# A change to a kernel

A Trainium2 kernel in Tile. Each change is traced through the code before it is run; then its result is given, and at the end why.

## The inputs

From the reference program:

~~~python
D_MODEL = 2048
BATCH = 1
SEQ = 512
DEPTH = 1
RNN_WIDTH = D_MODEL
RNN_BLOCKS = 16
CONV_WIDTH = 4
RG_C = 8.0
N_HEADS = 16
HEAD_DIM = D_MODEL // N_HEADS
KV_RANK = 512
IDX_HEADS = 16
IDX_DIM = 64
TOPK_MAX = 256
Q_BLOCK = 128
PEER_HEADS = 8
PEER_KEYS = 128
PEER_EXPERTS = PEER_KEYS * PEER_KEYS
PEER_QDIM = 256
PEER_TOPK = 16
PEER_CHUNK = 128
EPS = 1e-6
SPLITS = (RNN_WIDTH, N_HEADS * HEAD_DIM, KV_RANK, IDX_HEADS * IDX_DIM, IDX_DIM, IDX_HEADS, D_MODEL, D_MODEL)
IN_WIDTH = sum(SPLITS)
kernel_name = "hybrid_rglru_dsa_peer"
_drawn_inputs = setup_inputs
def setup_inputs(seed: int = 0) -> dict:
    key = jax.random.key(seed)
    ks = jax.random.split(key, 24)
    f32 = jnp.float32
    nrm = lambda k, shape, scale: jax.random.normal(k, shape, f32) * scale
    gain = lambda k, shape: 1.0 + 0.05 * jax.random.normal(k, shape, f32)
    bw = RNN_WIDTH // RNN_BLOCKS
    a_c = jax.random.uniform(ks[9], (DEPTH, RNN_WIDTH), f32, 0.9, 0.999)
    a = a_c ** (1.0 / RG_C)
    rg_lambda = jnp.log(a) - jnp.log1p(-a)
    return {
        "x": nrm(ks[0], (BATCH, SEQ, D_MODEL), 1.0),
        "norm_mix_g": gain(ks[1], (DEPTH, D_MODEL)),
        "w_in": nrm(ks[2], (DEPTH, D_MODEL, IN_WIDTH), D_MODEL ** -0.5),
        "conv_w": nrm(ks[3], (DEPTH, CONV_WIDTH, RNN_WIDTH), CONV_WIDTH ** -0.5),
        "conv_b": nrm(ks[4], (DEPTH, RNN_WIDTH), 0.02),
        "rg_wa": nrm(ks[5], (DEPTH, RNN_BLOCKS, bw, bw), bw ** -0.5),
        "rg_ba": nrm(ks[6], (DEPTH, RNN_WIDTH), 0.1),
        "rg_wx": nrm(ks[7], (DEPTH, RNN_BLOCKS, bw, bw), bw ** -0.5),
        "rg_bx": nrm(ks[8], (DEPTH, RNN_WIDTH), 0.1),
        "rg_lambda": rg_lambda,
        "kv_norm_g": gain(ks[10], (DEPTH, KV_RANK)),
        "w_uk": nrm(ks[11], (DEPTH, N_HEADS, KV_RANK, HEAD_DIM), KV_RANK ** -0.5),
        "w_uv": nrm(ks[12], (DEPTH, N_HEADS, KV_RANK, HEAD_DIM), KV_RANK ** -0.5),
        "idx_ln_g": gain(ks[13], (DEPTH, IDX_DIM)),
        "idx_ln_b": nrm(ks[14], (DEPTH, IDX_DIM), 0.02),
        "w_o": nrm(ks[15], (DEPTH, D_MODEL, D_MODEL), D_MODEL ** -0.5),
        "norm_ffn_g": gain(ks[16], (DEPTH, D_MODEL)),
        "peer_wq": nrm(ks[17], (DEPTH, D_MODEL, PEER_HEADS * PEER_QDIM), D_MODEL ** -0.5),
        "peer_keys1": nrm(ks[18], (DEPTH, PEER_KEYS, PEER_QDIM // 2), (PEER_QDIM // 2) ** -0.5),
        "peer_keys2": nrm(ks[19], (DEPTH, PEER_KEYS, PEER_QDIM // 2), (PEER_QDIM // 2) ** -0.5),
        "peer_u": nrm(ks[20], (DEPTH, PEER_EXPERTS, D_MODEL), D_MODEL ** -0.5),
        "peer_v": nrm(ks[21], (DEPTH, PEER_EXPERTS, D_MODEL), PEER_HEADS ** -0.5),
        "norm_final_g": gain(ks[22], (D_MODEL,)),
    }
def setup_inputs(seed=0):
    import zlib
    import numpy as np
    out = dict(_drawn_inputs(seed))
    spreads = {}
    factors = {'rg_ba': 3.35, 'kv_norm_g': 3.354, 'idx_ln_g': 2.763, 'idx_ln_b': 4.143, 'rg_bx': 4.19}
    for name, (base, spread) in spreads.items():
        noise = np.random.default_rng([zlib.crc32(name.encode()), seed]).standard_normal(out[name].shape)
        drawn = base * np.exp(spread * noise) if base else spread * noise
        out[name] = __import__('jax').numpy.asarray(drawn.astype(out[name].dtype))
    for name, factor in factors.items():
        out[name] = (out[name] * factor).astype(out[name].dtype)
    return out
~~~

## The kernel

This version passes the check below. Parts that the changes do not touch are left out, as marked.

~~~python
from collections import deque
from contextlib import ExitStack
import concourse.bass as bass
import concourse.tile as tile
from concourse import mybir
from concourse.masks import make_identity
F32 = mybir.dt.float32
F32R = mybir.dt.float32r
U32 = mybir.dt.uint32
BF16 = mybir.dt.bfloat16
AF = mybir.ActivationFunctionType
OP = mybir.AluOpType
AX = mybir.AxisListType
S = 512
# ... lines 15 to 23 stand in the diff
E_CONST = 2.718281828459045
BLOCKS = ((0, 0, 1, 16), (16, 1, 3, 8), (40, 4, 4, 4), (56, 8, 8, 1))
def bcast_row(ap, n):
    return bass.AP(tensor=ap.tensor, offset=ap.offset, ap=[[0, 128], [1, n]])
class Pieces:
    def __init__(self, nc, raws, parts, plan, split, load_ahead, split_ahead):
        self.nc, self.raws, self.parts, self.plan, self.split = nc, raws, parts, plan, split
        self.la, self.sa = load_ahead, split_ahead
        self.raw, self.out = {}, {}
        self.loaded = self.done = self.cur = 0
        self.after = {}
        self.extra = None
    def load_to(self, n):
# ... lines 37 to 43 stand in the diff
            for f in self.after.pop(self.loaded, ()):
                f()
            self.loaded += 1
    def split_to(self, n):
        while self.done < min(n, len(self.plan)):
            self.load_to(self.done + 1)
            r, w = self.raw.pop(self.done)
            hi = self.parts.tile([128, 1024], F32R, name="whi")
            lo = self.parts.tile([128, 1024], F32R, name="wlo")
            self.split(hi[:, :w], lo[:, :w], r[:, :w], self.plan[self.done][2])
            self.out[self.done] = (hi, lo)
            self.done += 1
    def next(self, key, ahead=None):
        assert self.plan[self.cur][0] == key, (self.plan[self.cur][0], key)
        i = self.cur
        self.cur += 1
        self.load_to(i + 1)
        self.split_to(i + 1 + (self.sa if ahead is None else ahead))
        self.load_to(i + 1 + self.la)
        return self.out.pop(i)
def program(tc, a, out):
# ... lines 65 to 67 left out
    def pool(stack, name, bufs=1, **kw):
        return stack.enter_context(tc.tile_pool(name=name, bufs=bufs, reuse_waits="tile", **kw))
# ... lines 70 to 72 left out
    big2 = pool(wide, "big2", side="right")
    raws = pool(root, "raws", 3)
# ... lines 75 to 84 left out
        (lo_eng or nc.vector).tensor_tensor(out=lo, in0=src, in1=hi.bitcast(F32), op=OP.subtract)
    plan = []
    V, G = nc.vector, nc.gpsimd
    for kp in range(KT):
        plan.append((("nat", kp), a["wnat"][:, kp], V))
    def plan_col(name, c, eng=V):
        for hf in range(2):
            plan.append(((name, c, hf), a[name][c, hf], eng))
    for c in range(40):
        plan_col("wt", c)
    for hd in range(16):
        plan_col("wt", 40 + 2 * hd)
        if hd % 2 == 0:
            for j in range(2):
                plan.append((("wukv", hd // 2, j), a["wukv"][hd // 2, j], V))
        plan_col("wt", 41 + 2 * hd)
    for n in range(4):
        for kp in range(8):
# ... lines 103 to 112 stand in the diff
        i0 = max(i for k, i in order if k == "u") + 1
        order += [("u", i) for i in range(i0, min(i0 + n, 128))]
    for kind, i in order:
        if kind == "u":
            for hf in range(2):
                plan.append((("u", i, hf), a["ut"][i, hf], G if i < GT0 else V))
        else:
            for pc in range(KT):
                plan.append((("v", i, pc), a["vt"][i, pc], V))
    W = Pieces(nc, raws, parts, plan, split, 5, 2)
    bg = deque()
    def step(n):
        if callable(n):
            n()
            return
        for _ in range(min(n, len(bg))):
            bg.popleft()()
    def flush():
# ... lines 131 to 135 left out
    def col_tile(name, c, xh, xl, p=None, fill=1, t0=0, mid=None):
        p = acc() if p is None else p
        for hf in range(2):
            whi, wlo = W.next((name, c, hf))
            for j in range(8):
                k = hf * 8 + j
                cs = slice(j * 128, (j + 1) * 128)
# ... lines 143 to 147 left out
    ident = consts.tile([128, 128], F32, name="ident")
    half = consts.tile([128, 1], F32, name="half")
    def rstd(v_out, ss, n, scale):
        nc.vector.tensor_scalar(v_out, ss, scale, EPS, op0=OP.mult, op1=OP.add)
        nc.gpsimd.tensor_tensor(out=v_out, in0=v_out, in1=half.to_broadcast([128, n]), op=OP.pow)
    def to_T(nat, th, tl, t, psum=tmp):
        for q in range(KT // 4):
            p = psum()
            for j in range(4):
                k = q * 4 + j
                nc.tensor.transpose(p[:, j * 128:(j + 1) * 128], nat[:, k * 128:(k + 1) * 128], ident)
            sl = (slice(None), slice(q * 4, q * 4 + 4), slice(t * 128, (t + 1) * 128))
            split(th[sl], tl[sl], p.rearrange("p (k t) -> p k t", k=4))
    xg = big.tile([128, KT, S], F32, name="xg", tag="M")
    xn = big2.tile([128, NT, D], F32, name="xn", tag="Tl")
    fst = ExitStack()
    fp = pool(fst, "fp")
    st = ExitStack()
    ixp = pool(st, "ixp")
    nat = pool(st, "nat")
    st0 = ExitStack()
    np_ = pool(st0, "norm", 3)
    H = {}
    rs = nat.tile([128, NT], F32, name="rs")
    gT = nat.tile([128, KT], F32, name="gmT")
    dr0 = pool(st, "dr0", space=bass.MemoryType.DRAM)
# ... lines 174 to 180 left out
    W.after = {0: [load_xt(1, 2)], 1: [load_xt(2, 4)], 2: [load_xt(4, 6), load_xn(0)], 3: [load_xn(1)],
               4: [load_xt(6, 8)], 5: [load_xn(2)], 6: [load_xt(8, 10)], 7: [load_xn(3)], 8: [load_xt(10, 12)],
               10: [load_xt(12, 14)], 11: [load_xt(14, 16)]}
    W.load_to(1)
    make_identity(nc, ident)
    nc.vector.memset(half, -0.5)
# ... lines 187 to 191 left out
    X = {}
# ... lines 193 to 195 left out
    def x_piece(k):
# ... lines 197 to 199 left out
        X[k] = xh, xl
    def x_stat(t):
        nc.scalar.activation(xn[:, t], xn[:, t], AF.Square, accum_out=rs[:, t:t + 1])
    def x_rstd():
        rsB = X["rs"] = nat.tile([128, S], F32, name="rsB", tag="zr")
        rstd(rs, rs, NT, 1.0 / D)
        nc.sync.dma_start(rsd.rearrange("(t p) -> p t", p=128), rs)
        nc.sync.dma_start(rsB, bass.AP(tensor=rsd.tensor, offset=rsd.offset, ap=[[0, 128], [1, S]]))
    def h_scale(k):
        if 0 <= k < KT:
            nc.vector.tensor_tensor(out=xg[:, k], in0=xg[:, k], in1=X["rs"], op=OP.mult)
# ... lines 211 to 226 left out
    W.split_to(1)
    x_gain(1)
    x_piece(1)
    W.split_to(2)
# ... lines 231 to 237 left out
    def load_consts():
        nc.sync.dma_start(kvg, bcast_row(a["kvg"], 512))
        nc.sync.dma_start(ig, bcast_row(a["idxg"], 64))
        nc.sync.dma_start(ib, bcast_row(a["idxb"], 64))
        nc.sync.dma_start(chan, a["chan"])
    W.after[13] = [load_consts]
    CW, CB, BA, BX, LAM = 0, 4, 5, 6, 7
# ... lines 245 to 248 left out
    def softplus0():
# ... lines 250 to 253 left out
        nc.gpsimd.tensor_tensor(out=lt[:, 1], in0=ebase.to_broadcast([128, 16]), in1=lt[:, 0], op=OP.pow)
    def softplus1():
        nc.vector.tensor_scalar(lt[:, 2], lt[:, 1], 2.0, None, op0=OP.add)
# ... lines 257 to 260 left out
        for k in range(8, -1, -1):
            nc.gpsimd.tensor_mul(lt[:, 4], lt[:, 4], lt[:, 3])
            nc.gpsimd.tensor_scalar(lt[:, 4], lt[:, 4], 1.0 / (2 * k + 1), None, op0=OP.add)
        nc.gpsimd.tensor_mul(lt[:, 4], lt[:, 4], lt[:, 2])
    def softplus2():
        nc.vector.tensor_scalar(lt[:, 5], chan[:, LAM], -1.0, 0.0, op0=OP.mult, op1=OP.max)
        nc.vector.scalar_tensor_tensor(sp[:, 0], lt[:, 4], 2.0, lt[:, 5], op0=OP.mult, op1=OP.add)
# ... lines 268 to 275 left out
    def nat_mm(kp, t, w):
        sl = slice(t * 128, (t + 1) * 128)
        for j in range(2):
            c = slice(j * 296, (j + 1) * 296)
            mm3(pk[t][j][:, :296], X[kp][0][:, sl], X[kp][1][:, sl], w[0][:, c], w[1][:, c], kp == 0, kp == KT - 1)
    HP0 = 9
    for kp in range(KT - 1):
        w = W.next(("nat", kp))
# ... lines 284 to 300 left out
    w14, w15 = w, W.next(("nat", KT - 1))
    for t in range(NT):
        nat_mm(KT - 2, t, w14)
        nat_mm(KT - 1, t, w15)
        nc.scalar.activation(nts[:, t, :296], pk[t][0][:, :296], AF.Copy, scale=rs[:, t:t + 1])
# ... lines 306 to 315 left out
    def kv_sq():
        nc.vector.tensor_scalar(wi, nts[:, :, 576:592], 2.0 ** -5, None, op0=OP.mult)
        nc.vector.tensor_reduce(out=ns[:, 1], in_=KI, axis=AX.X, op=OP.add)
        sq = nat.tile([128, 512], F32, name="sq")
        for t in range(NT):
            nc.scalar.activation(sq, CN[:, t], AF.Square, accum_out=ns[:, 0, t:t + 1])
        nc.vector.tensor_scalar(ns[:, 1], ns[:, 1], -1.0 / 64, None, op0=OP.mult)
        nc.vector.tensor_tensor(out=KI, in0=KI, in1=ns[:, 1, :, None].to_broadcast(B64), op=OP.add)
        nc.vector.tensor_tensor(out=k2[:, :, 1], in0=KI, in1=KI, op=OP.mult)
        nc.vector.tensor_reduce(out=ns[:, 2], in_=k2[:, :, 1], axis=AX.X, op=OP.add)
        rstd(ns[:, 2], ns[:, 2], NT, 1.0 / 64)
        rstd(ns[:, 0], ns[:, 0], NT, 1.0 / 512)
    def kv_ln():
        nc.vector.tensor_tensor(out=KI, in0=KI, in1=ns[:, 2, :, None].to_broadcast(B64), op=OP.mult)
        nc.vector.tensor_tensor(out=KI, in0=KI, in1=ig[:, None, :].to_broadcast(B64), op=OP.mult)
        for j in range(2):
            nc.vector.tensor_tensor(out=k2[:, :, j], in0=KI, in1=ib[:, None, :].to_broadcast(B64), op=OP.add)
# ... lines 333 to 335 left out
    def kv_T(t):
        sl = slice(t * 128, (t + 1) * 128)
        p = tmp()
        for j in range(4):
            nc.tensor.transpose(p[:, j * 128:(j + 1) * 128], CN[:, t, j * 128:(j + 1) * 128], ident)
        split(cTh[:, :, sl], cTl[:, :, sl], p.rearrange("p (k t) -> p k t", k=4))
        p2 = tmp()
        nc.tensor.transpose(p2[:, :128], k2[:, t].rearrange("p a d -> p (a d)"), ident)
        nc.scalar.copy(kH[:, sl], p2[:, :128])
        for e, r in enumerate((slice(0, 64), slice(64, 128))):
            nc.vector.tensor_tensor(out=kL[e][r, sl], in0=p2[r, :128], in1=kH[r, sl].bitcast(F32), op=OP.subtract)
    def scores(c, q):
        for i in range(1, NT):
            sl = slice((i - 1) * 128, i * 128)
            n = (i + 1) * 128
            for e in range(2):
# ... lines 352 to 355 left out
                r = ixp.tile([128, S], F32, name="r", bufs=2)
# ... lines 357 to 359 left out
                else:
                    nc.vector.scalar_tensor_tensor(mask[i], r[:, :n], wi[:, i, hd:hd + 1], mask[i],
                                                   op0=OP.mult, op1=OP.add)
    bg.extend([lambda: None, kv_sq, lambda: (kv_ln(), kv_rms()), lambda: (kv_T(0), kv_T(1)),
               lambda: (kv_T(2), kv_T(3))])
    wait = deque()
    for c in range(8):
        p = col_tile("wt", c, hTh, hTl, fill=1, t0=128)
        q = [ixp.tile([128, S - 128], F32R, name=f"qi{e}", bufs=3) for e in range(2)]
        ql = ixp.tile([128, S - 128], F32R, name="qil", bufs=2)
        h0, h1 = slice(0, 64), slice(64, 128)
# ... lines 371 to 376 left out
        if len(wait) > 1 or c > 2:
            scores(*wait.popleft())
        wait.append((c, q))
# ... lines 380 to 396 left out
    sel = deque([select] + [top8] * 16 + [selected])
    RP = {}
    def rt(name, w=S, dt=F32, bufs=1):
        return RP["p"].tile([128, w], dt, name=name, bufs=bufs)
    def rnn_in(n, pxr):
# ... lines 402 to 407 left out
        xc = rt("xc", bufs=2)
        nc.scalar.activation(xc, xb[:, 1:1 + S], AF.Identity, bias=chan[:, CB, n:n + 1],
                             scale=chan[:, CW, n:n + 1])
        for i in range(1, 4):
            nc.vector.scalar_tensor_tensor(xc, xb[:, 1 + i:1 + i + S], chan[:, CW + i, n:n + 1], xc,
                                           op0=OP.mult, op1=OP.add)
# ... lines 414 to 418 left out
    def rnn_gates(n, xc, xch, xcl, gwh, gwl, pgr):
# ... lines 420 to 424 left out
        def s1():
            nc.scalar.activation(thr, pr, AF.Tanh, bias=hb[:, 0, n:n + 1], scale=0.5)
            nc.scalar.activation(thi, pi, AF.Tanh, bias=hb[:, 1, n:n + 1], scale=0.5)
            nc.scalar.activation(thg, pgr, AF.Tanh, scale=0.5)
        def s2():
            nc.scalar.activation(e, thr, AF.Exp, bias=sp[:, 2, n:n + 1], scale=sp[:, 2, n:n + 1])
            nc.scalar.activation(T, thr, AF.Tanh, bias=sp[:, 1, n:n + 1], scale=sp[:, 1, n:n + 1])
            nc.vector.scalar_tensor_tensor(u, thi, 1.0, xc, op0=OP.add, op1=OP.mult)
            nc.vector.tensor_scalar(e, e, 0.5, 0.5, op0=OP.mult, op1=OP.add)
        def s3():
            nc.vector.scalar_tensor_tensor(av, T, 1.0, e, op0=OP.add, op1=OP.mult)
            nc.vector.scalar_tensor_tensor(av, av, 2.0, e, op0=OP.subtract, op1=OP.mult)
            nc.scalar.activation(T, T, AF.Sqrt)
        def s4():
            nc.vector.scalar_tensor_tensor(T, T, -1.0, av, op0=OP.mult, op1=OP.mult)
            nc.vector.tensor_scalar(av, av, -2.0, -1.0, op0=OP.mult, op1=OP.add)
            nc.vector.tensor_mul(u, u, T)
            nc.vector.tensor_tensor_scan(out=h, data0=av, data1=u, initial=0.0, op0=OP.mult, op1=OP.add)
            nc.vector.scalar_tensor_tensor(mixed[:, n], thg, 1.0, h, op0=OP.add, op1=OP.mult)
        bg.extend([s1, s2, s3, s4])
    pend = None
    for n in range(16):
        pxr = col_tile("wt", 8 + 2 * n, hTh, hTl, fill=1)
        if n == 0:
            while wait:
                scores(*wait.popleft())
            st.close()
# ... lines 452 to 459 left out
        for _ in range(2):
            if sel:
                bg.append(sel.popleft())
# ... lines 463 to 465 left out
    def qk_softmax(hd, qh, ql, kh, kl):
# ... lines 467 to 469 left out
        for i in range(NT):
            n = (i + 1) * 128
            m = max(n, 256)
            sl = slice(i * 128, (i + 1) * 128)
            pl = acc() if e and i < 2 else tmp()
            mm3(pl[:, :m], qh[:, sl], ql[:, sl], kh[:, e, :m], kl[:, e, :m], True, True)
            P = ap_.tile([128, n], F32, name=f"P{i}")
            sm = ap_.tile([128, 3], F32, name="sm", bufs=4)
            nc.vector.tensor_tensor_reduce(out=P, in0=pl[:, :n], in1=mask[i], scale=-(128 ** -0.5),
                                           scalar=3e38, op0=OP.add, op1=OP.min, accum_out=sm[:, 0:1])
            nc.scalar.activation(P, P, AF.Exp, bias=sm[:, 0:1], scale=-1.0, accum_out=sm[:, 1:2])
            Ps.append(P)
            SM.append(sm)
# ... lines 483 to 487 left out
    def p_T(Ps):
        PTh, PTl = AP_["PT"]
        for i in range(NT):
            n = (i + 1) * 128
            pt = tmp()
            for k in range(i + 1):
                nc.tensor.transpose(pt[:, k * 128:(k + 1) * 128], Ps[i][:, k * 128:(k + 1) * 128], ident)
# ... lines 495 to 497 left out
            split(dst(PTh), dst(PTl), pt[:, :n].rearrange("p (k q) -> p k q", q=128))
    def o_T(hd, vh, vl, thg):
# ... lines 500 to 502 left out
        for k in range(4):
            q0 = min(k * 128, 256)
            cs = slice(k * 384 + q0, k * 384 + S)
            vs = slice(e * 128, (e + 1) * 128)
            mm3(po[:, q0:], vh[:, k, vs], vl[:, k, vs], PTh[:, cs], PTl[:, cs], k == 0, k == 3)
        nc.vector.scalar_tensor_tensor(thg, thg, 1.0, po, op0=OP.add, op1=OP.mult)
        nc.gpsimd.tensor_tensor(out=mixed[:, hd], in0=mixed[:, hd], in1=thg, op=OP.add)
    last = None
    for hd in range(16):
        p = col_tile("wt", 40 + 2 * hd, hTh, hTl, fill=3)
        if hd == 0:
            while sel:
                bg.append(sel.popleft())
            flush()
            st2.close()
            st = ExitStack()
            ap_ = AP_["p"] = pool(st, "ap")
# ... lines 520 to 529 left out
        if hd % 2 == 0:
            ukh, ukl = W.next(("wukv", hd // 2, 0))
            kh = ap_.tile([128, 2, S], F32R, name="kh")
            kl = ap_.tile([128, 2, S], F32R, name="kl")
            for e in range(2):
                p = acc()
                for c in range(4):
                    cs = slice(c * 256 + e * 128, c * 256 + e * 128 + 128)
# ... lines 538 to 542 left out
            uvh, uvl = W.next(("wukv", hd // 2, 1))
            vh = ap_.tile([128, 4, 256], F32R, name="vh")
            vl = ap_.tile([128, 4, 256], F32R, name="vl")
            for t2 in range(2):
                p = acc()
                for t in range(2):
                    sl = slice((t2 * 2 + t) * 128, (t2 * 2 + t + 1) * 128)
                    for c in range(4):
                        cs = slice(c * 256, c * 256 + 256)
# ... lines 552 to 557 left out
        pg = col_tile("wt", 41 + 2 * hd, hTh, hTl, fill=3)
        thg = ap_.tile([128, S], F32, name="athg", bufs=2)
        nc.scalar.activation(thg, pg, AF.Tanh, scale=0.5)
        last = ((hd, vh, vl), Ps, thg)
    p_T(last[1])
    mTh = big2.tile([128, KT, S], F32R, name="mTh", tag="Th")
    mTl = big2.tile([128, KT, S], F32R, name="mTl", tag="Tl")
    for k in range(2):
        split(mTh[:, k], mTl[:, k], mixed[:, k])
    o_T(*last[0], last[2])
    for k in range(2, KT):
        split(mTh[:, k], mTl[:, k], mixed[:, k])
    st.close()
    fst.close()
    pe = ExitStack()
    dp = pool(pe, "dp")
    h2g = dp.tile([128, D], F32, name="h2g")
    ss = dp.tile([128, NT, 4], F32, name="ss2")
# ... lines 576 to 586 stand in the diff
    gf = xp.tile([128, D], F32, name="gf", bufs=1)
    nc.gpsimd.dma_start(gf, bcast_row(a["gffn"], D))
    rs4 = dp.tile([128, NT], F32, name="rs4")
    def h2_rstd(t):
        rs = rs4[:, t:t + 1]
        nc.gpsimd.tensor_scalar(rs, ss[:, t, 3:], 1.0 / D, rs, op0=OP.mult, op1=OP.add)
        nc.gpsimd.tensor_tensor(out=rs, in0=rs, in1=half, op=OP.pow)
    for t in range(NT):
        H[t] = h2g if t == 0 else xp.tile([128, D], F32, name="h2n", bufs=3)
    def h2_nat(t):
        a1, a2, a3 = slice(0, 1024), slice(1024, 1536), slice(1536, 2048)
        nc.scalar.activation(H[t][:, a1], H[t][:, a1], AF.Copy, scale=rs4[:, t:t + 1])
        nc.vector.tensor_scalar(H[t][:, a2], H[t][:, a2], rs4[:, t:t + 1], None, op0=OP.mult)
# ... lines 600 to 607 stand in the diff
        XS = []
        for t in range(NT):
            xs = xp.tile([128, 512], F32, name="xs")
            nc.sync.dma_start(xs, a["x"][t * 128:(t + 1) * 128, ns])
            XS.append(xs)
        def wo_mm(t, kp, whi, wlo):
            sl = slice(t * 128, (t + 1) * 128)
            for j in range(2):
                k = kp * 2 + j
                c = slice(j * 512, (j + 1) * 512)
                mm3(pa[t], mTh[:, k, sl], mTl[:, k, sl], whi[:, c], wlo[:, c], k == 0, k == KT - 1)
        def x1_out(t):
            X1[t] = x1A[:, ns] if t == 0 else xp.tile([128, 512], F32, name="x1t")
            nc.vector.scalar_tensor_tensor(X1[t], pa[t], 0.5, XS[t], op0=OP.mult, op1=OP.add)
            nc.scalar.activation(XS[t], X1[t], AF.Square, accum_out=ss[:, t, n:n + 1])
            if t:
                nc.gpsimd.dma_start(x1d[(t - 1) * 128:t * 128, ns], X1[t])
        late_ = 2 if n == 3 else 0
        for kp in range(8 - late_):
            w = W.next(("wo", n, kp))
            for t in range(NT):
                wo_mm(t, kp, *w)
        if late_:
            h2h, h2l = mTh, mTl
            ws = [W.next(("wo", n, 8 - late_ + j), 2 - j) for j in range(late_)]
            for t in range(NT):
# ... lines 634 to 637 left out
                if t >= 2:
                    to_T(H.pop(t - 2), h2h, h2l, t - 2, acc)
                h2_nat(t)
        else:
            for t in range(NT):
                x1_out(t)
            for t in range(NT):
                nc.vector.tensor_tensor(out=H[t][:, ns], in0=X1[t], in1=gf[:, ns], op=OP.mult)
        if n == 2:
            nc.vector.tensor_reduce(out=rs4, in_=ss[:, :, :3], axis=AX.X, op=OP.add)
            nc.vector.tensor_scalar(rs4, rs4, 1.0 / D, EPS, op0=OP.mult, op1=OP.add)
    p0 = acc()
    w0 = [W.next(("wq", 0, hf), 1 - hf) for hf in range(2)]
    def wq0(t0):
        for k in range(KT):
            cs = slice(k % 8 * 128, k % 8 * 128 + 128)
            mm3(p0[:, t0:t0 + 256], w0[k // 8][0][:, cs], w0[k // 8][1][:, cs], h2h[:, k, t0:t0 + 256],
                h2l[:, k, t0:t0 + 256], k == 0, k == KT - 1)
    to_T(H.pop(2), h2h, h2l, 2)
    wq0(0)
    to_T(H.pop(3), h2h, h2l, 3)
    W.split_to(W.cur + 1)
    wq0(256)
    xsp.close()
    NLO = 8192 // ND - KT
    hc = pool(pe, "hc")
    h2m = big.tile([128, 8192], F32R, name="h2m", tag="M")
    h2r = hc.tile([128, KT - NLO, ND], F32R, name="h2r")
    h2v = h2m[:, :(KT + NLO) * ND].rearrange("p (k t) -> p k t", t=ND)
    def dense(k):
# ... lines 668 to 675 stand in the diff
    rowno = kx.tile([128, 16, 16], BF16, name="rowno")
    nc.gpsimd.iota(rowno, pattern=[[1, 16], [0, 16]], base=0, channel_multiplier=0,
                   allow_small_or_imprecise_dtypes=True)
    iota = kx.tile([128, 128], F32, name="iota")
    nc.gpsimd.iota(iota, pattern=[[1, 128]], base=0, channel_multiplier=0, allow_small_or_imprecise_dtypes=True)
    idx = kx.tile([128, 2, NT, 8, 16], F32, name="idx")
    ga = kx.tile([128, NT, 8, 16], F32, name="ga")
    tk = pool(tks, "tk")
    bgb = deque()
    def wq_fill():
        for _ in range(4):
            if bg:
                bg.popleft()()
            if bgb:
                bgb.popleft()()
    B4 = [128, NT, 16, 16]
    def key_scores(c, qT):
        pss = tmp()
        for t in range(NT):
            nc.tensor.matmul(pss[:, t * 128:(t + 1) * 128], qT[:, t * 128:(t + 1) * 128], kT[:, c % 2],
                             start=True, stop=True)
        sc = tk.tile([128, NT, 128], F32, name="sc", bufs=2)
        nc.scalar.copy(sc, pss.rearrange("p (t k) -> p t k", t=NT))
        hd, hf = divmod(c, 2)
        if hf == 0:
            key_scores.v = tk.tile([128, 2, NT, 16], F32, name="v12", bufs=2)
            key_scores.i = tk.tile([128, 2, NT, 16], U32, name="i12", bufs=2)
        v12, i12 = key_scores.v, key_scores.i
        for r in range(2):
            s8 = slice(r * 8, r * 8 + 8)
# ... lines 706 to 716 left out
        if hf == 1:
            bg.append(lambda: merge(hd, v12, i12))
    def merge(hd, v12, i12):
        i12f = tk.tile([128, 2, NT, 16], BF16, name="i12f", bufs=2)
        cand = tk.tile([128, NT, 64], F32, name="cand", bufs=2)
        tv = tk.tile([128, NT, 16], F32, name="tv", bufs=2)
        tp = tk.tile([128, NT, 16], U32, name="tp", bufs=2)
        def c1():
            for o, a0, na, nb in BLOCKS:
                B = [128, NT, na, nb]
                nc.vector.tensor_tensor(out=cand[:, :, o:o + na * nb].rearrange("p t (a b) -> p t a b", a=na),
                                        in0=v12[:, 0, :, a0:a0 + na, None].to_broadcast(B),
                                        in1=v12[:, 1, :, None, :nb].to_broadcast(B), op=OP.add)
            nc.scalar.copy(i12f, i12)
        bgb.append(c1)
        cd = [cand[:, t] for t in range(NT)]
        for r in range(2):
            s8 = slice(r * 8, r * 8 + 8)
# ... lines 735 to 745 left out
        xi = tk.tile([128, 2, NT, 16], U32, name="xi")
        xf = tk.tile([128, 4, NT, 16], F32, name="xf")
        abf = tk.tile([128, 2, NT, 16], BF16, name="abf", bufs=2)
        gs = tk.tile([128, NT], F32, name="gs")
        gh = ga[:, :, hd]
        def d1():
# ... lines 752 to 758 left out
            nc.vector.scalar_tensor_tensor(xf[:, 0], xi[:, 0], -11.0, xi[:, 1], op0=OP.add, op1=OP.add)
            nc.vector.tensor_tensor(out=xf[:, 0], in0=xf[:, 0], in1=xf[:, 1], op=OP.add)
            nc.vector.tensor_scalar(xf[:, 1], xf[:, 0], 8.0, 8.0, op0=OP.mult, op1=OP.add)
            nc.vector.tensor_scalar(xf[:, 2], xf[:, 0], 4.0, 24.0, op0=OP.mult, op1=OP.add)
# ... lines 763 to 771 left out
                                    in1=rowno[:, None].to_broadcast(B4), op=OP.is_equal)
            (nc.vector if hd == 7 else nc.gpsimd).tensor_tensor(
                out=eqs[hf], in0=eqs[hf], in1=i12f[:, hf, :, :, None].to_broadcast(B4), op=OP.mult)
        def d3():
            nc.vector.tensor_reduce(out=gs, in_=gh, axis=AX.X, op=OP.add)
            nc.vector.reciprocal(gs, gs)
            nc.vector.tensor_tensor(out=gh, in0=gh, in1=gs[:, :, None].to_broadcast([128, NT, 16]), op=OP.mult)
        def d4(hf):
            nc.vector.tensor_reduce(out=idx[:, hf, :, hd], in_=eqs[hf].rearrange("p t e s -> p t s e"),
                                    axis=AX.X, op=OP.add)
        bgb.extend([d1, lambda: d2(0), lambda: d2(1), d3, lambda: d4(0), lambda: d4(1)])
    prev = None
    for c in range(16):
        p = col_tile("wq", c, h2h, h2l, fill=wq_fill) if c else p0
        if prev:
            key_scores(*prev)
        qT = tk.tile([128, S], F32, name="pqT", bufs=2)
        nc.scalar.copy(qT, p)
# ... lines 790 to 796 stand in the diff
    def u_tile(i, fill, mid=None):
        p = pw.tile([128, 512], F32, name="pw")
        for hf in range(2):
            whi, wlo = W.next(("u", i, hf))
            for j in range(8):
                k = hf * 8 + j
                cs = slice(j * 128, (j + 1) * 128)
                mm3(p[:, :ND], whi[:, cs], wlo[:, cs], *dense(k), k == 0, k == KT - 1)
                if mid and j % 2:
                    mid()
            step(fill)
        z = ep["z"].tile([128, ND], F32, name="z")
        nc.scalar.activation(z, p[:, :ND], AF.Gelu)
        if i < NZ:
            nc.scalar.dma_start(zd[i], z)
        else:
            ZR[i] = z
    def load_g(g):
        gi = GI[g] = ep["zp"].tile([128, NCH, 8, CH], F32, name="gi")
        nc.sync.dma_start(gi, gd[:, :, g * 8:g * 8 + 8].rearrange("c p i t -> p c i t"))
    def load_z(i):
        if i < NZ:
            z = ZR[i] = ep["z"].tile([128, ND], F32, name="z")
            nc.sync.dma_start(z, zd[i])
    def make_a(i):
        z = ZR.pop(i)
        zv = z.rearrange("p (c t) -> p c t", c=NCH)
        nc.vector.tensor_tensor(out=zv, in0=zv, in1=GI[i // 8][:, :, i % 8], op=OP.mult)
        ah = ep["zp"].tile([128, ND], F32R, name="ah", bufs=9)
        al = ep["zp"].tile([128, ND], F32R, name="al", bufs=9)
        split(ah, al, z)
        AR[i] = (ah, al)
    RES = {}
    def v_piece(g, pc):
        whi, wlo = W.next(("v", g, pc))
        res = pc % 4 == 3
        if res and g == 0:
            RES[pc] = pr.tile([128, 512], F32, name=f"pr{pc // 4}")
        p = RES[pc] if res else pw.tile([128, 512], F32, name="pw")
        for i in range(8):
            cs = slice(i * 128, i * 128 + 128)
            ah, al = AR[g * 8 + i]
            mm3(p[:, :ND], whi[:, cs], wlo[:, cs], ah, al, i == 0 and (not res or g == 0),
                i == 7 and (not res or g == NG - 1))
        yo = yT[:, pc // 4 * 3 + pc % 4] if not res else None
        if res and g == NG - 1:
            yo = RES[pc] = ep["z"].tile([128, ND], F32, name="z")
            nc.scalar.copy(yo, p[:, :ND])
        elif not res and g == 0:
            nc.scalar.copy(yo, p[:, :ND])
        elif not res:
            nc.vector.tensor_tensor(out=yo, in0=yo, in1=p[:, :ND], op=OP.add)
    early = ExitStack()
    def gT_prep(t):
        srcs = [idx[:, 0, t], idx[:, 1, t], ga[:, t]]
        pt = pgp.tile([128, 512], F32, name="pg")
        for j, s in enumerate(srcs):
            nc.tensor.transpose(pt[:, j * 128:(j + 1) * 128], s.rearrange("p h s -> p (h s)"), ident)
        o = ep["p"].tile([128, 3, 128], F32, name="gT", bufs=2)
        nc.scalar.copy(o, pt[:, :384].rearrange("p (a t) -> p a t", a=3))
        return o
    def g_batch(tok):
        c, b = divmod(tok - T0, CH)
        if b == 0:
            ep["stg"] = ep["p"].tile([128, 128, CH], F32, name="stg", bufs=2)
        stg = ep["stg"]
        if "gT" not in ep or tok % 128 == 0:
            ep["gT"] = gT_prep(tok // 128)
        iT = ep["gT"]
        j0 = tok % 128
        e1 = ep["p"].tile([128, 4, 128], F32, name="e1", bufs=3)
        e2 = ep["p"].tile([128, 4, 128], F32, name="e2", bufs=3)
# ... lines 869 to 875 left out
        P = []
        def mm():
# ... lines 878 to 880 left out
            P.append(p.rearrange("p (t i) -> p i t", t=4))
        def copy():
            nc.scalar.copy(stg[:, :, b:b + 4], P[0])
            if b + 4 == CH:
# ... lines 885 to 889 left out
    pw = pool(vps, "pw", 4, space=bass.MemoryType.PSUM)
    pgs = ExitStack()
    pgp = pool(pgs, "pgp", 3, space=bass.MemoryType.PSUM)
    GRATE = 0.5
    late = ExitStack()
    lp = pool(late, "late", side="right")
    zs = ExitStack()
    ep = {"z": pool(zs, "zearly", 2, side="right")}
    u_tile(0, wq_fill)
    u_tile(1, wq_fill)
    flush()
    while bgb:
        bgb.popleft()()
    exf = tk.tile([128, 128], F32, name="exf")
    ex1 = tk.tile([128, 128], U32, name="ex1")
    def expert(dst, t):
        nc.vector.scalar_tensor_tensor(exf, idx[:, 0, t].rearrange("p h s -> p (h s)"), 128.0,
                                       idx[:, 1, t].rearrange("p h s -> p (h s)"), op0=OP.mult, op1=OP.add)
        nc.vector.tensor_copy(dst, exf)
# ... lines 909 to 933 stand in the diff
            kind, w, s = seq[st_["issued"]]
            r = lp.tile([128, D], F32, name="rows", bufs=3)
            nc.gpsimd.indirect_dma_start(out=r, out_offset=None, in_=a[kind],
                                         in_offset=bass.IndirectOffsetOnAxis(ap=SETS[w][0][:, s:s + 1], axis=0))
            rows[st_["issued"]] = r
            st_["issued"] += 1
# ... lines 940 to 946 stand in the diff
            nc.vector.scalar_tensor_tensor(r, r, 1.0, hg, op0=OP.mult, op1=OP.mult, accum_out=zg[:, s:s + 1])
            if s % GS == GS - 1:
                sl = slice(s + 1 - GS, s + 1)
                nc.scalar.activation(zg[:, sl], zg[:, sl], AF.Gelu)
                nc.gpsimd.tensor_tensor(out=zg[:, sl], in0=zg[:, sl], in1=gs[:, sl], op=OP.mult)
        else:
            nc.vector.scalar_tensor_tensor(y, r, zg[:, s:s + 1], y, op0=OP.mult, op1=OP.add)
        st_["used"] += 1
    def gather(rate):
        st_["credit"] += rate
        while st_["credit"] >= 1 and st_["used"] < len(seq):
            st_["credit"] -= 1
            use()
    RG = 0.3
    def gather_g():
# ... lines 962 to 968 stand in the diff
    def g_mid():
        slot[0] += GRATE
        if slot[0] < 1:
            return
        slot[0] -= 1
        for steps in list(todo):
            steps.pop()()
        if todo and not todo[0]:
            todo.popleft()
        if toks:
            todo.append(g_batch(toks.popleft()))
    i = GT0
    while toks or todo:
        u_tile(i, gather_g, g_mid)
        i += 1
    pgs.close()
    pr = pool(vps, "pr", space=bass.MemoryType.PSUM)
    early.close()
    kxs.close()
    zs.close()
    ev = ExitStack()
# ... lines 990 to 1016 stand in the diff
            group = n + 1
            if n == NG - 1:
                break
            for pc in range(KT):
                if pc == 2:
                    load_g(n + 1)
                if pc == 9:
                    for j in range(8):
                        load_z(n * 8 + 8 + j)
                v_piece(n, pc)
# ... lines 1027 to 1088 stand in the diff
    ev.close()
    late.close()
    vps.close()
    pe.close()
    root.close()
def layout(inp):
    import numpy as np
    f = {k: np.asarray(v) for k, v in inp.items()}
    c = np.ascontiguousarray
    def tiles(w):
        n = w.shape[1] // 128
        return w.reshape(2, 8, 128, n, 128).transpose(3, 0, 2, 1, 4).reshape(n, 2, 128, 1024)
    w = f["w_in"][0]
    o = np.cumsum([0, 2048, 2048, 512, 1024, 64, 16, 2048, 2048])
    xr, q, ckv, qi, ki, wi, gr, ga = [w[:, o[i]:o[i + 1]] for i in range(8)]
    inter = lambda p, r: np.stack([tiles(p), tiles(r)], 1).reshape(32, 2, 128, 1024)
    d = {}
    d["x"] = c(f["x"][0])
    d["xt"] = c(f["x"][0].T.reshape(16, 128, 512).transpose(1, 0, 2))
    d["g_mix"] = c(f["norm_mix_g"][0].reshape(16, 128).T)
    d["wt"] = c(np.concatenate([tiles(qi), inter(xr, gr), inter(q, ga)], 0))
# ... lines 1110 to 1121 left out
    d["keysT"] = c(np.stack([f["peer_keys1"][0].T, f["peer_keys2"][0].T], 1))
# ... lines 1123 to 1126 left out
    d["gfin"] = c(f["norm_final_g"])
    return d
def kernel(**inputs):
# ... lines 1130 to 1135 left out
    for name, arr in data.items():
        arrays[f"in_{name}"] = arr
        aps[name] = nc.dram_tensor(f"in_{name}", arr.shape, mybir.dt.from_np(arr.dtype), kind="ExternalInput").ap()
    out = nc.dram_tensor("out_y", (S, D), F32, kind="ExternalOutput").ap()
# ... lines 1140 to 1142 left out
    return r.results[0]["out_y"].reshape(1, S, D)
~~~

## The check

Each version is built for the chip and then run in the instruction-level simulator with its race detector on. The run must end, and the outputs must be finite and agree with the reference within bounds. A version can fail by a data race, a semaphore race, a deadlock, NaN or inf, wrong values, a read of memory that it has not written, or a refusal by the build. The simulator fills memory that was never written with NaN and refuses most reads of bytes that still belong to an earlier tile. Tile gives a tile its slot at its first write; tiles of one tag take their slots in the order in which the code first writes them, while other ready work may be reordered; a deadlock over slots is found when the kernel is built. The race detector takes semaphore waits and drains, with what follows from them, as order. Queue order serves between TensorE's matmuls and transposes, except in the row-tile case below; on another engine it does not order a compute instruction's write after an earlier compute instruction's read, whatever the distance. It also counts as data races, when nothing orders them, two engines on one PSUM bank and 32-partition quadrant, reads included; two matmuls from different row tiles of one tiling mode into one bank and quadrant; and two Pool instructions in which different Q7 cores both read or both write the same 16 partitions, the cores being counted from each operand's start partition. A wait on an engine's compute instruction covers its earlier compute instructions. Most reads of SBUF or PSUM bytes last written under another tensor's name are refused, padding included.

## Change 1, to the kernel above

~~~diff
--- before.py
+++ after.py
@@ -15,9 +15,11 @@
 D = 2048
 KT = D // 128
 NT = S // 128
-R = 32
-T0 = 128 + R
+SETR = (32, 16)
+T0 = 128 + sum(SETR)
 ND = S - T0
+CH = 28
+NRAW2 = 2
 EPS = 1e-6
 NEG = -1e30
 SENT = -3e38
@@ -37,7 +39,7 @@
         while self.loaded < min(n, len(self.plan)):
             key, src, eng = self.plan[self.loaded]
             w = src.shape[-1]
-            pool_ = self.extra if self.extra and self.loaded % 4 == 3 else self.raws
+            pool_ = self.extra if self.extra and self.loaded % (3 + NRAW2) > 2 else self.raws
             r = pool_.tile([128, 1024], F32, name="raw")
             self.nc.sync.dma_start(r[:, :w], src)
             self.raw[self.loaded] = (r, w)
@@ -103,10 +105,11 @@
             plan.append((("wo", n, kp), a["wo"][n, kp], V))
     for c in range(16):
         plan_col("wq", c, G if c else V)
-    GT0 = 3
+    GT0 = 5
+    U0 = 34
     NG = 16
-    NZ = 38
-    order = [("u", i) for i in range(32)]
+    NZ = U0 + 6
+    order = [("u", i) for i in range(U0)]
     for g in range(NG):
         order.append(("v", g))
         n = 2 if g < 3 else 3 if g == 3 else 8
@@ -576,11 +579,14 @@
     ex = dp.tile([128, 128], U32, name="ex")
     ga0 = dp.tile([128, 128], F32, name="ga0")
     h2gB = dp.tile([128, D], F32, name="h2gB")
-    exB = dp.tile([128, R], U32, name="exB")
-    gaB = dp.tile([128, R], F32, name="gaB")
+    exB = [dp.tile([128, R], U32, name=f"exS{w}") for w, R in enumerate(SETR)]
+    gaB = [dp.tile([128, R], F32, name=f"gaS{w}") for w, R in enumerate(SETR)]
+    kT = dp.tile([128, 2, 128], F32, name="kT")
+    nc.gpsimd.dma_start(kT, a["keysT"])
     x1A = dp.tile([128, D], F32, name="x1A")
     dram = pool(pe, "dram", space=bass.MemoryType.DRAM)
     x1d = dram.tile([S - 128, D], F32, name="x1d")
+    h2d = dram.tile([T0 - 128, D], F32, name="h2d")
     X1 = {}
     xsp = ExitStack()
     xp = pool(xsp, "xp", 4)
@@ -600,8 +606,7 @@
         nc.vector.scalar_tensor_tensor(H[t][:, a3], X1[t], rs4[:, t:t + 1], gf[:, a3],
                                        op0=OP.mult, op1=OP.mult)
         if t == 1:
-            for q in range(128 // R):
-                nc.gpsimd.dma_start(h2gB[q * R:(q + 1) * R], H[1][:R])
+            nc.gpsimd.dma_start(h2d, H[1][:T0 - 128])
     for n in range(4):
         ns = slice(n * 512, (n + 1) * 512)
         pa = [tmp() if n % 2 else acc() for t in range(NT)]
@@ -668,8 +673,6 @@
         return h2v[:, k], h2v[:, KT + k] if k < NLO else h2r[:, k - NLO]
     kxs, tks = ExitStack(), ExitStack()
     kx = pool(kxs, "kx")
-    kT = kx.tile([128, 2, 128], F32, name="kT")
-    nc.sync.dma_start(kT, a["keysT"])
     nc.gpsimd.dma_start(h2v[:, :KT], h2h[:, :, T0:])
     nc.gpsimd.dma_start(h2v[:, KT:], h2l[:, :NLO, T0:])
     nc.gpsimd.dma_start(h2r, h2l[:, NLO:, T0:])
@@ -790,7 +793,6 @@
         prev = (c, qT)
     vps = ExitStack()
     zd = dram.tile([NZ, 128, ND], F32, name="zd")
-    CH = 32
     NCH = ND // CH
     gd = dram.tile([NCH, 128, 128, CH], F32, name="gd")
     ZR, AR, GI = {}, {}, {}
@@ -909,25 +911,45 @@
     expert(ex, 0)
     nc.vector.tensor_copy(ga0, ga[:, 0].rearrange("p h s -> p (h s)"))
     expert(ex1, 1)
-    for q in range(128 // R):
-        ps_, ss_ = slice(q * R, (q + 1) * R), slice(q * R, (q + 1) * R)
-        nc.gpsimd.dma_start(exB[ps_], ex1[:R, ss_])
-        nc.gpsimd.dma_start(gaB[ps_], ga[:R, 1].rearrange("p h s -> p (h s)")[:, ss_])
+    for i in range(2, GT0):
+        u_tile(i, 0)
+    r0 = 0
+    for w, R in enumerate(SETR):
+        for q in range(128 // R):
+            ps_, ss_ = slice(q * R, (q + 1) * R), slice(q * R, (q + 1) * R)
+            nc.gpsimd.dma_start(exB[w][ps_], ex1[r0:r0 + R, ss_])
+            nc.gpsimd.dma_start(gaB[w][ps_], ga[r0:r0 + R, 1].rearrange("p h s -> p (h s)")[:, ss_])
+        r0 += R
     tks.close()
     ep["p"] = pool(early, "early")
     GS = 16
     yB = lp.tile([128, D], F32, name="yB")
-    nc.gpsimd.memset(yB, 0.0)
-    nc.gpsimd.dma_start(yB[:R], x1d[:R])
     zgA = lp.tile([128, 128], F32, name="zgA")
-    zgB = lp.tile([128, R], F32, name="zgB")
-    SETS = ((ex, h2g, ga0, zgA, x1A), (exB, h2gB, gaB, zgB, yB))
-    blocks = [(0, s) for s in range(0, 128, GS)] + [(1, s) for s in range(0, R, GS)]
+    zgB = [lp.tile([128, R], F32, name=f"zgS{w}") for w, R in enumerate(SETR)]
+    SETS = [(ex, h2g, ga0, zgA, x1A, 128, 0)]
+    for w, R in enumerate(SETR):
+        SETS.append((exB[w], h2gB, gaB[w], zgB[w], (yB, h2gB)[w], R, 128 + sum(SETR[:w])))
+    blocks = []
+    for w, st in enumerate(SETS):
+        n = st[0].shape[1]
+        blocks += [(w, s) for s in range(0, n, GS)]
+    def set_input(w):
+        _, hg, _, _, _, R, row = SETS[w]
+        for q in range(128 // R):
+            nc.gpsimd.dma_start(hg[q * R:(q + 1) * R], h2d[row - 128:row - 128 + R])
+    def set_sum(w):
+        _, _, _, _, y, R, row = SETS[w]
+        nc.gpsimd.memset(y, 0.0)
+        nc.gpsimd.dma_start(y[:R], x1d[row - 128:row - 128 + R])
     seq = []
     for j in range(len(blocks) + 1):
         for kind, b in (("u", j), ("v", j - 1)):
             if 0 <= b < len(blocks):
                 seq += [(kind, blocks[b][0], blocks[b][1] + s) for s in range(GS)]
+    before = {0: [lambda: set_input(1), lambda: set_sum(1)]}
+    if len(SETS) > 2:
+        before[seq.index(("u", 1, SETR[0] - 1)) + 1] = [lambda: set_input(2)]
+        before[seq.index(("u", 2, SETR[1] - 1)) + 1] = [lambda: set_sum(2)]
     rows, st_ = {}, {"issued": 0, "used": 0, "credit": -1.5}
     def issue(n):
         while st_["issued"] < min(n, len(seq)):
@@ -940,7 +962,9 @@
     def use():
         k = st_["used"]
         kind, w, s = seq[k]
-        _, hg, gs, zg, y = SETS[w]
+        _, hg, gs, zg, y, _, _ = SETS[w]
+        for f in before.pop(k, ()):
+            f()
         issue(k + 3)
         r = rows.pop(k)
         if kind == "u":
@@ -962,7 +986,6 @@
         gather(RG)
     def gather_v():
         gather(rate)
-    u_tile(2, 0)
     issue(2)
     toks = deque(range(T0, S, 4))
     todo, slot = deque(), [0]
@@ -990,27 +1013,92 @@
     ep["zp"] = pool(ev, "zp", side="right")
     ep["z"] = pool(ev, "z", 8, side="right")
     yT = ep["zp"].tile([128, 12, ND], F32, name="yT")
-    W.extra = pool(ev, "raw2", side="right")
+    W.extra = pool(ev, "raw2", NRAW2, side="right")
     made = [0]
+    gl = h2g
+    CHK = [(T0 + c * 128, min(128, ND - c * 128)) for c in range((ND + 127) // 128)]
+    NS = len(SETS)
+    fs = lp.tile([128, NS + len(CHK), 4], F32, name="fs")
+    rf = lp.tile([128, NS + len(CHK)], F32, name="rf")
+    XD = []
+    side = deque((w, st[4], st[5], st[6]) for w, st in enumerate(SETS))
+    def side_load():
+        nc.gpsimd.dma_start(gl, bcast_row(a["gfin"], D))
+        for _, y, R, _ in list(side)[1:]:
+            n = 64
+            while n >= R:
+                x = lp.tile([128, D], F32, name="rows", bufs=3)
+                nc.gpsimd.dma_start(x[:n], y[n:2 * n])
+                nc.vector.tensor_tensor(out=y[:n], in0=y[:n], in1=x[:n], op=OP.add)
+                n //= 2
+        for row, P in CHK:
+            x = lp.tile([128, D], F32, name="rows", bufs=3)
+            nc.gpsimd.dma_start(x[:P], x1d[row - 128:row - 128 + P])
+            XD.append(x)
+    def side_out():
+        w = side.popleft()
+        for d in range(4):
+            normed(*w[:3], d)
+        final_out(*w)
+    def normed(w, X, P, d):
+        ds_ = slice(d * 512, (d + 1) * 512)
+        r = rf[:P, w:w + 1]
+        sq = ep["z"].tile([128, ND], F32, name="z")[:, :256].bitcast(BF16)
+        nc.scalar.activation(sq[:P], X[:P, ds_], AF.Square, accum_out=fs[:P, w, d:d + 1])
+        if d == 3:
+            nc.vector.tensor_scalar(r, fs[:P, w, 3:], 1.0 / D, r, op0=OP.mult, op1=OP.add)
+            nc.gpsimd.tensor_tensor(out=r, in0=r, in1=half[:P], op=OP.pow)
+        nc.vector.tensor_tensor(out=X[:P, ds_], in0=X[:P, ds_], in1=gl[:P, ds_], op=OP.mult)
+        if d == 2:
+            nc.vector.tensor_reduce(out=r, in_=fs[:P, w, :3], axis=AX.X, op=OP.add)
+            nc.vector.tensor_scalar(r, r, 1.0 / D, EPS, op0=OP.mult, op1=OP.add)
+    def final_out(w, X, P, row):
+        r = rf[:P, w:w + 1]
+        a0, a1 = slice(0, 1024), slice(1024, D)
+        nc.vector.tensor_scalar(X[:P, a0], X[:P, a0], r, None, op0=OP.mult)
+        nc.scalar.activation(X[:P, a1], X[:P, a1], AF.Copy, scale=r)
+        for a_ in (a0, a1):
+            nc.sync.dma_start(out[row:row + P, a_], X[:P, a_])
+    def quarter(d):
+        ds_ = slice(d * 512, (d + 1) * 512)
+        for c, (row, P) in enumerate(CHK):
+            pt = pw.tile([128, 512], F32, name="pw")
+            for j in range(4):
+                y = RES[d * 4 + 3] if j == 3 else yT[:, d * 3 + j]
+                nc.tensor.transpose(pt[:P, j * 128:(j + 1) * 128], y[:, c * 128:c * 128 + P], ident)
+            nc.vector.tensor_tensor(out=XD[c][:P, ds_], in0=XD[c][:P, ds_], in1=pt[:P], op=OP.add)
+            if d < 3:
+                normed(NS + c, XD[c], P, d)
+        if d == 3:
+            for c, (row, P) in enumerate(CHK):
+                normed(NS + c, XD[c], P, d)
+            for c, (row, P) in enumerate(CHK):
+                final_out(NS + c, XD[c], P, row)
     def make_some(n, stop):
         while n and made[0] < stop and made[0] in ZR:
             make_a(made[0])
             made[0] += 1
             n -= 1
     group = 0
-    assert i < 30
+    assert i < U0 - 2
     rate = (len(seq) - st_["used"]) / (2 * (124 - i) + KT * (NG - 1))
     for kind, n in order[i:]:
         if kind == "u":
-            if n == 29:
+            if n == U0 - 3:
                 load_g(0)
-            if n == 30:
+            if n == U0 - 2:
                 for j in range(8):
                     load_z(j)
             def fill():
                 gather_v()
-                make_some(2, min((group + 1) * 8, n))
+                make_some(3 if n < NZ else 1, min((group + 1) * 8, n))
             u_tile(n, fill)
+            if n == 124:
+                while st_["used"] < len(seq):
+                    use()
+                side_load()
+            if n > 124 and side:
+                side_out()
         else:
             make_some(8, n * 8 + 8)
             assert made[0] >= n * 8 + 8
@@ -1027,62 +1115,10 @@
                 step(gather_v)
             for j in range(8):
                 AR.pop(n * 8 + j)
-    while st_["used"] < len(seq):
-        use()
-    gl = h2g
-    nc.gpsimd.dma_start(gl, bcast_row(a["gfin"], D))
-    CHK = [(T0 + c * 128, min(128, ND - c * 128)) for c in range((ND + 127) // 128)]
-    fs = lp.tile([128, 2 + len(CHK), 4], F32, name="fs")
-    rf = lp.tile([128, 2 + len(CHK)], F32, name="rf")
-    n = 64
-    while n >= R:
-        nc.gpsimd.dma_start(h2gB[:n], yB[n:2 * n])
-        nc.vector.tensor_tensor(out=yB[:n], in0=yB[:n], in1=h2gB[:n], op=OP.add)
-        n //= 2
-    def normed(w, X, P, d):
-        ds_ = slice(d * 512, (d + 1) * 512)
-        r = rf[:P, w:w + 1]
-        sq = ep["zp"].tile([128, 512], BF16, name="sq")
-        nc.scalar.activation(sq[:P], X[:P, ds_], AF.Square, accum_out=fs[:P, w, d:d + 1])
-        nc.vector.tensor_tensor(out=X[:P, ds_], in0=X[:P, ds_], in1=gl[:P, ds_], op=OP.mult)
-        if d == 2:
-            nc.vector.tensor_reduce(out=r, in_=fs[:P, w, :3], axis=AX.X, op=OP.add)
-            nc.vector.tensor_scalar(r, r, 1.0 / D, EPS, op0=OP.mult, op1=OP.add)
-        if d == 3:
-            nc.gpsimd.tensor_scalar(r, fs[:P, w, 3:], 1.0 / D, r, op0=OP.mult, op1=OP.add)
-            nc.gpsimd.tensor_tensor(out=r, in0=r, in1=half[:P], op=OP.pow)
-    def final_out(w, X, P, row):
-        r = rf[:P, w:w + 1]
-        a0, a1 = slice(0, 1024), slice(1024, D)
-        nc.vector.tensor_scalar(X[:P, a0], X[:P, a0], r, None, op0=OP.mult)
-        nc.scalar.activation(X[:P, a1], X[:P, a1], AF.Copy, scale=r)
-        for a_ in (a0, a1):
-            nc.sync.dma_start(out[row:row + P, a_], X[:P, a_])
-    XD = []
-    for row, P in CHK:
-        x = lp.tile([128, D], F32, name="rows", bufs=3)
-        nc.gpsimd.dma_start(x[:P], x1d[row - 128:row - 128 + P])
-        XD.append(x)
-    side = deque([(0, x1A, 128, 0), (1, yB, R, 128)])
-    def quarter(d):
-        for c, (row, P) in enumerate(CHK):
-            pt = pw.tile([128, 512], F32, name="pw")
-            for j in range(4):
-                y = RES[d * 4 + 3] if j == 3 else yT[:, d * 3 + j]
-                nc.tensor.transpose(pt[:P, j * 128:(j + 1) * 128], y[:, c * 128:c * 128 + P], ident)
-            ds_ = slice(d * 512, (d + 1) * 512)
-            nc.vector.tensor_tensor(out=XD[c][:P, ds_], in0=XD[c][:P, ds_], in1=pt[:P], op=OP.add)
-            normed(2 + c, XD[c], P, d)
-            if d == 3:
-                final_out(2 + c, XD[c], P, row)
+    assert not side
     g = NG - 1
     for pc in range(KT):
         v_piece(g, pc)
-        if pc in (0, 5):
-            w = side.popleft()
-            for d in range(4):
-                normed(*w[:3], d)
-            final_out(*w)
         if pc % 4 == 0 and pc:
             quarter(pc // 4 - 1)
     quarter(3)
~~~

### Trace

1. Hunks in order.
- Constants: `SETR=(32,16)`, `T0=176`, `ND=336`, `CH=28`, `NRAW2=2`.
- `load_to`: `loaded % 5 > 2` selects the extra pool.
- Plan: `GT0=5`, `U0=34`, `NZ=40`.
- `dp`: lists `exB`, `gaB`; `kT` moves in from `kx`; DRAM `h2d` [48, D].
- `h2_nat(1)`: one DMA to `h2d` replaces four into `h2gB`.
- Experts: `u_tile` 2 to 4 run earlier, index copies per set, three `SETS`, `set_input`, `set_sum`, `before`.
- Tail: `side_load`, `side_out` and `normed` move into the u loop; `sq` lives in tag `z`; `quarter` is reordered; `raw2` has 2 buffers.

2. Do the shapes divide? 336 = 12*28, so `NCH=12`, and 28 is a multiple of 4. The first token 176 gives (c,b)=(0,0); token 288 gives 112, so c=4, b=0; the last, 508, gives 332 = 11*28+24, and `b + 4 == CH` fires. `gT_prep` runs on the first token and at 256 and 384. `NLO = 8192//336 - 16 = 8`; 24*336 = 8064 elements fit `h2m`; `h2r` is [128,8,336], which serves k from 8 to 15 through `h2r[:, k - NLO]`. These agree.

3. Plan order against calls. `u_tile(0)`, `(1)`, then `range(2, GT0)` gives 2,3,4, then `i = GT0`. There are 84 batches. `g_mid` is called 8 times a tile at 0.5, so 4 slots a tile: about 22 tiles plus the pipeline tail, so i ends near 27 or 28. `assert i < U0 - 2` needs below 32; it holds. The length of the steps list is partly left out, but a few slots cannot use up 4 tiles. `load_g(0)` at 31 follows the last `gd` write.

4. Order after 34: v0: 34,35; v1: 36,37; v2: 38,39; v3: 40..42; v4: 43..50; and eights up to v13: 115..122; v14: 123..127; v15. Group 4 needs 32..39, present before v4. `side_load` comes at 124; `side_out` at 125, 126, 127 empties three sets, and `assert not side` holds.

5. Can the 8 `z` slots deadlock? At n=32 eight `load_z` fill all slots; `u_tile(32)` calls `fill` twice before its activation, so 6 are consumed first. At v3, pc 9, `load_z(32..39)` takes eight; u40 is not below `NZ`, so 1 per half: 2 freed, 1 resident, 7 held; u41 gives 6; u42 gives 5; `make_some(8, 40)` leaves 3. u43..50 with stop 48 end with 48, 49, 50 held. u124 leaves one held; each `normed` takes one transient `z`. In v15 the four `RES` tiles plus transient `sq` tiles stay within 8. All releases stand before the new writes in code order.

6. `ah`/`al` have 9 buffers: at most 8 of the next group are made after the earlier group's v pieces are issued, `min((group + 1) * 8, n)`. `gi` has one buffer: `load_g(n + 1)` at pc 2 follows `assert made[0] >= n * 8 + 8`, so all readers of the old one precede it.

7. Raw ring, with the default `ahead`: loads reach i+6 and splits i+3, three outstanding. Any five consecutive loads take three `raws` and two `raw2` slots. With the default `ahead`, each reused slot's split is already traced when its load is issued.

8. Set indices. Set 0 of the small ones: R=32, q 0..3, `ex1[0:32, 32q:...]`. The second: R=16, r0=32, q 0..7, `ex1[32:48, 16q:16q+16]` into partitions 16q. `set_input(2)` reads `h2d[32:48]` since row=160. `set_sum` reads `x1d[32:48]`. Partition 16q+r means token 160+r everywhere. `h2d` is fully written from `H[1][:48]` after the three column ranges are scaled.

9. Is `h2gB` overwritten too soon? Blocks: 8 of set 0, 2 of set 1, 1 of set 2. seq at j=9: u(1,16..31), v(1,0..15); j=10: u(2,0..15), v(1,16..31); j=11: v(2,..). `before` after ("u",1,31) runs `set_input(2)` once set 1's last u read is traced; after ("u",2,15) `set_sum(2)` clears `h2gB` when its inputs are used, ahead of ("v",2,0). For k=0, both calls for set 1 precede any set 1 entry. The automatic dependencies cover DVE reads against the Pool and DMA writes.

10. Final folding: R=32 uses n=64,32; R=16 uses n=64,32,16. DMA moves the upper half to `x[:n]`, so the vector operands all start at partition 0. Five temporaries and three `XD` tiles rotate through three `rows` slots; gathers are already finished by `while st_["used"] < len(seq)`. XD keeps three, matching `CHK` (176,128), (304,128), (432,80), and nothing asks for `rows` later. `gl = h2g` is only an alias; the DMA into it comes after all set 0 use.

11. `sq`: `[:, :256].bitcast(BF16)` is 512 bf16 of a 336-word tile, legal for ScalarE into SBUF. `tensor_scalar` on VectorE with pointer `r` and output `r` is all SBUF at one start partition. d=2 prepares `r` before d=3 uses it, in `side_out` and `quarter` alike. `half` is F32. PSUM: `pw` 4 banks and the four `pr` tiles, one accumulation group each; the Trainium skill's PSUM page warns that one group's `first_mm` clears another's bits in the same bank, and here no two groups share a bank.

12. Space. In the wo phase, taking `parts` as 3 buffers (its line is left out): parts 24576, raws 12288, big 32768, big2 65536, dp about 27088, xp 49152, ident and half 516: about 211924, against about 208 KiB. This is tight, about 1 KiB left. The late phase: 69632 root, 27088 dp, 10752 `h2r`, lp about 33600, `zp` 51072, `z` 10752, `raw2` 8192, 516: about 211604. That also fits, on the same assumption. Against before, the late phase shrinks: +4096 for `raw2` and +1024 for `kT`, against 1920 for `h2r`, 1024 for the old `sq`, and 2944 for the narrower ND tiles. The wo phase grows 1152 bytes. Unseen constants could matter.

13. Added Pool work: the memset and DMAs into `y[:R]` overlap in bytes, but they are on different processors and tracked. The copies of `ex1` come before `tks.close()`. `kT` is loaded once before `key_scores` reads it. The name `st` is rebound to a tuple after its stack was closed, and `st.close()` is not called later in the printed lines. Any unseen use of the deleted `R` would be caught at tracing; none is printed.

14. Weighing: no order, index or slot fault was found. The riskiest new access is the reuse of `h2gB` as input and then as sum, closed by `before[seq.index(("u", 2, SETR[1] - 1)) + 1]`. The remaining doubt is wo-phase space. The forecast is a pass.

Verdict before the run: it passes the check (chance of passing: 80 in 100).

### Result

The version passed the check. It also gave the right result on a Trainium2 chip.

## Why change 1 passed

A near version deadlocked:

~~~text
DeadlockException: Deadlock detected!
Tile ga0_8669 (needed by I-12256, InstDMACopy from kernel.py::921) is waiting for a slot of tag 'ga0' (without tag= or offset=, a tile's tag is its name) of pool 'dp' (bufs=1); all of that tag's slots are held by ga0_8665.
Tile raw_12353 (needed by I-12354, InstDMACopy from kernel.py::44) is waiting for a slot of tag 'raw' (without tag= or offset=, a tile's tag is its name) of pool 'raws' (bufs=3); all of that tag's slots are held by raw_12196, raw_12226, raw_12300.
If the tiles on a line above must be live at the same time, raise bufs= for their tag or give some of them another tag.
  line 1176, in kernel: with tile.TileContext(nc) as tc:
~~~

From that version to this one:

~~~diff
--- before.py
+++ after.py
@@ -580,6 +580,6 @@
     ga0 = dp.tile([128, 128], F32, name="ga0")
     h2gB = dp.tile([128, D], F32, name="h2gB")
-    exB = [dp.tile([128, R], U32, name=f"ex{w}") for w, R in enumerate(SETR)]
-    gaB = [dp.tile([128, R], F32, name=f"ga{w}") for w, R in enumerate(SETR)]
+    exB = [dp.tile([128, R], U32, name=f"exS{w}") for w, R in enumerate(SETR)]
+    gaB = [dp.tile([128, R], F32, name=f"gaS{w}") for w, R in enumerate(SETR)]
     kT = dp.tile([128, 2, 128], F32, name="kT")
     nc.gpsimd.dma_start(kT, a["keysT"])
@@ -926,5 +926,5 @@
     yB = lp.tile([128, D], F32, name="yB")
     zgA = lp.tile([128, 128], F32, name="zgA")
-    zgB = [lp.tile([128, R], F32, name=f"zg{w}") for w, R in enumerate(SETR)]
+    zgB = [lp.tile([128, R], F32, name=f"zgS{w}") for w, R in enumerate(SETR)]
     SETS = [(ex, h2g, ga0, zgA, x1A, 128, 0)]
     for w, R in enumerate(SETR):
~~~

The place where it could most easily break is the tag space of pool `dp`, which has one buffer per tag. A tile's default tag is its name, as the message states. `ga0 = dp.tile([128, 128], F32, name="ga0")` must stay live while `use()` multiplies set 0's gates, `gs[:, sl]`, into `zg[:, sl]`. `gaB` for w=0 must be filled earlier, by `nc.gpsimd.dma_start(gaB[w][ps_], ...)`, before the gather loop starts.

`name=f"gaS{w}"` gives that tile its own tag. In the near version `f"ga{w}"` produced "ga0" again. The message names exactly this: ga0_8669, needed by an InstDMACopy, waits for the one slot held by ga0_8665. The holder's last reads come later in the code and need gathers that likely stand behind that copy on the Pool queue. The raw_12353 line, with all three `raws` slots held, is likely the stall spreading to the weight ring.

The `exS` and `zgS` renames meet no printed clash: `ex1` lives in `tk`, `dp` has only `ex`, and `lp` has `zgA`. The order in which `h2gB` serves as input and then as sum is kept right by `before[...]`.

The trace in hindsight. No step traced the tag names: step 1 lists the `dp` lists without their names, and step 14's "no order, index or slot fault was found" was reached without testing f-string names against `ga0`. The pass was forecast for mostly sound but incomplete reasons.

Step 11 is false in "here no two groups share a bank": `quarter` puts four transposes into one `pw` bank. The PSUM page calls that fine because nothing accumulates.

Step 13 is false in "Any unseen use of the deleted `R` would be caught at tracing": `for w, R in enumerate(SETR):` in `program` leaves a local `R` of 16, so a use in `program` after that loop would silently read 16.

Recounts hold: 84 batches, `NLO` 8, 211924 bytes in the wo phase, five fold temporaries plus three `XD` tiles. Step 12 guessed three `parts` buffers, and step 3 rested partly on left-out lines. The result settles the doubts about space and about the `z` slots.

To carry over. When single tiles become a list named by an f-string, expand every generated name and compare it with the names already in that pool: with bufs=1, a match to a tile that is still live can deadlock the build.
